# A change to a kernel

A Trainium2 kernel in raw Bass. Each change is traced through the code before it is run; then its result is given, and at the end why.

## The inputs

From the reference program:

~~~python
D_MODEL = 1024
BATCH = 1
SEQ = 512
DEPTH = 2
CHUNK = 64
Q_BLOCK = 128
D_FF = 2816
EPS = 1e-6
ROPE_BASE = 10000.0
ROPE_DIM = 32
MLA_HEADS = 8
MLA_Q_RANK = 256
MLA_KV_RANK = 128
MLA_NOPE = 64
MLA_ROPE = ROPE_DIM
MLA_V = 64
GLA_HEADS = 4
GLA_DK = 32
GLA_DV = 64
GLA_GATE_RANK = 16
GLA_TAU = 16.0
RET_HEADS = 4
RET_DK = ROPE_DIM
RET_DV = 64
MLA_WIDTH = MLA_HEADS * MLA_V
GLA_WIDTH = GLA_HEADS * GLA_DV
RET_WIDTH = RET_HEADS * RET_DV
MIX_WIDTH = MLA_WIDTH + GLA_WIDTH + RET_WIDTH
IN_SPLITS = (
    MLA_Q_RANK, MLA_KV_RANK, MLA_ROPE,
    GLA_HEADS * GLA_DK, GLA_HEADS * GLA_DK, GLA_WIDTH,
    GLA_GATE_RANK, GLA_WIDTH,
    RET_HEADS * RET_DK, RET_HEADS * RET_DK, RET_WIDTH,
    RET_WIDTH,
)
D_IN = sum(IN_SPLITS)
kernel_name = "hybrid_mla_gla_retention_macaron"
_drawn_inputs = setup_inputs
def setup_inputs(seed: int = 0) -> dict:
    key = jax.random.key(seed)
    ks = jax.random.split(key, 24)
    f32 = jnp.float32
    nrm = lambda k, shape, fan_in: jax.random.normal(k, shape, f32) * (fan_in ** -0.5)
    gain = lambda k, n: 1.0 + 0.02 * jax.random.normal(k, (DEPTH, n), f32)
    x = jax.random.normal(ks[0], (BATCH, SEQ, D_MODEL), f32)
    offset = jax.random.randint(ks[1], (BATCH, 1), 0, SEQ, dtype=jnp.int32)
    positions = offset + jnp.arange(SEQ, dtype=jnp.int32)[None, :]
    return {
        "x": x,
        "positions": positions,
        "ffn1_pre_g": gain(ks[2], D_MODEL),
        "ffn1_post_g": gain(ks[3], D_MODEL),
        "ffn1_w_gate": nrm(ks[4], (DEPTH, D_MODEL, D_FF), D_MODEL),
        "ffn1_w_up": nrm(ks[5], (DEPTH, D_MODEL, D_FF), D_MODEL),
        "ffn1_w_down": nrm(ks[6], (DEPTH, D_FF, D_MODEL), D_FF),
        "mix_pre_g": gain(ks[7], D_MODEL),
        "mix_post_g": gain(ks[8], D_MODEL),
        "w_in": nrm(ks[9], (DEPTH, D_MODEL, D_IN), D_MODEL),
        "mla_q_norm_g": gain(ks[10], MLA_Q_RANK),
        "mla_w_q_up": nrm(ks[11], (DEPTH, MLA_Q_RANK, MLA_HEADS * (MLA_NOPE + MLA_ROPE)), MLA_Q_RANK),
        "mla_kv_norm_g": gain(ks[12], MLA_KV_RANK),
        "mla_w_kv_up": nrm(ks[13], (DEPTH, MLA_KV_RANK, MLA_HEADS * (MLA_NOPE + MLA_V)), MLA_KV_RANK),
        "gla_w_gate_up": nrm(ks[14], (DEPTH, GLA_GATE_RANK, GLA_HEADS * GLA_DK), GLA_GATE_RANK),
        "gla_b_gate": 0.1 * jax.random.normal(ks[15], (DEPTH, GLA_HEADS * GLA_DK), f32),
        "gla_norm_g": gain(ks[16], GLA_DV),
        "ret_norm_g": gain(ks[17], RET_DV),
        "w_out": nrm(ks[18], (DEPTH, MIX_WIDTH, D_MODEL), MIX_WIDTH),
        "ffn2_pre_g": gain(ks[19], D_MODEL),
        "ffn2_post_g": gain(ks[20], D_MODEL),
        "ffn2_w_gate": nrm(ks[21], (DEPTH, D_MODEL, D_FF), D_MODEL),
        "ffn2_w_up": nrm(ks[22], (DEPTH, D_MODEL, D_FF), D_MODEL),
        "ffn2_w_down": nrm(ks[23], (DEPTH, D_FF, D_MODEL), D_FF),
    }
def setup_inputs(seed=0):
    import zlib
    import numpy as np
    out = dict(_drawn_inputs(seed))
    spreads = {}
    factors = {'mla_q_norm_g': 8.0,
     'mla_kv_norm_g': 7.035,
     'gla_norm_g': 14.664,
     'ret_norm_g': 15.744,
     'ffn2_pre_g': 3.818,
     'ffn2_post_g': 5.538}
    for name, (base, spread) in spreads.items():
        noise = np.random.default_rng([zlib.crc32(name.encode()), seed]).standard_normal(out[name].shape)
        drawn = base * np.exp(spread * noise) if base else spread * noise
        out[name] = __import__('jax').numpy.asarray(drawn.astype(out[name].dtype))
    for name, factor in factors.items():
        out[name] = (out[name] * factor).astype(out[name].dtype)
    return out
~~~

## The kernel

This version passes the check below. Parts that the changes do not touch are left out, as marked.

~~~python
from contextlib import ExitStack
import concourse.bass as bass
from concourse import mybir
ALU = mybir.AluOpType
ACT = mybir.ActivationFunctionType
F32 = mybir.dt.float32
F32R = mybir.dt.float32r
I32 = mybir.dt.int32
AX_X = mybir.AxisListType.X
P = 128
SEQ = 512
D = 1024
DT = D // P
DEPTH = 2
FF = 2816
FT = FF // P
CHUNK = 64
NCHUNK = SEQ // CHUNK
BLK = SEQ // P
EPS = 1e-6
TAU = 16.0
HEADS = 8
NOPE, ROPE, DV = 64, 32, 64
# ... lines 24 to 26 left out
GV = GH * DV
GATE_RANK = 16
MASKED = -3.0e38
FFN_PAIRS = FT + FT // 2
IN_PAIRS, OUT_PAIRS = 8, 4
# ... lines 32 to 37 stand in the diff
G_Q, G_KV, G_GLA, G_RET = 48, 50, 51, 52
GAINS = 53
C_ID = 0
# ... lines 41 to 44 left out
C_QDEC = C_LOW + CHUNK
C_KDEC = C_QDEC + CHUNK
C_CDEC = C_KDEC + CHUNK
# ... lines 48 to 54 stand in the diff
C2 = 0.0019350051879882812
C3 = TWO_PI - C1 - C2
ROUND = 12582912.0
DVE_STEPS = 158
ACT_STEPS = 2
def hybrid_trunk(nc, x_in, positions, stream, gains_in, w_q_up, w_kv_up, w_gate_up, b_gate, consts, out):
    ctx = ExitStack()
    with ctx:
        def sb(name, shape, dt=F32, stack=ctx):
            return stack.enter_context(nc.sbuf_tensor(name, shape, dt))
        per_layer, ahead = {}, {}
        def sem(name, times, before=0):
            made = ctx.enter_context(nc.semaphore(name))
            per_layer[made], ahead[made] = times, before
            return made
        def counter(layer):
            def due(semaphore, n):
                return layer * per_layer[semaphore] + n + ahead[semaphore]
            return due
        ps = ctx.enter_context(nc.psum_tensor("ps", [P, 8, 512], F32))
        x = sb("x", [P, DT, SEQ])
        xH = sb("xH", [P, DT, SEQ], F32R)
        xL = sb("xL", [P, DT, SEQ], F32R)
        raw = sb("raw", [P, 2, 2 * SLAB])
# ... lines 79 to 86 stand in the diff
        sq = sb("sq", [P, 2, SEQ])
        acc = sb("acc", [P, SEQ])
        ident = sb("ident", [P, P])
        ones = sb("ones", [P, 1])
        ones_row = sb("ones_row", [P, P])
        gains_all = sb("gains_all", [P, DEPTH, GAINS])
        gains = sb("gains", [P, GAINS])
        mean = sb("mean", [P, 32])
# ... lines 95 to 101 left out
        share = sb("share", [P, 2])
        with ExitStack() as hidden:
            hH = sb("hH", [P, FT, SEQ], F32R, hidden)
            hL = sb("hL", [P, FT, SEQ], F32R, hidden)
        mq = sb("mq", [P, 2, SEQ])
        ckv = sb("ckv", [P, SEQ])
        krgg = sb("krgg", [P, SEQ])
        gq = sb("gq", [P, SEQ])
        gk = sb("gk", [P, SEQ])
        rq = sb("rq", [P, SEQ])
# ... lines 112 to 118 stand in the diff
        wkv = sb("wkv", [P, HEADS * (NOPE + DV)])
        wgu = sb("wgu", [P, GH * DK])
        bias = sb("bias", [P, GH * DK])
        const = sb("const", [P, CONSTS])
        zg = sb("zg", [P, SEQ])
        eb = sb("eb", [P, SEQ])
        enb = sb("enb", [P, SEQ])
# ... lines 126 to 151 left out
        landed = [sem(f"pair_landed{i}", 16 * PAIRS // 2) for i in range(2)]
        wH_ready = sem("wH_ready", PAIRS)
# ... lines 154 to 173 stand in the diff
        hH_ready = sem("hH_ready", 2 * FT)
        hL_ready = sem("hL_ready", 2 * FT)
        dve_step = sem("dve_step", DVE_STEPS)
# ... lines 177 to 215 left out
        mixL_ready = sem("mixL_ready", 8)
# ... lines 217 to 230 left out
        turn_kept = sem("turn_kept", HEADS * BLK)
        head_done = sem("head_done", HEADS)
# ... lines 233 to 243 stand in the diff
                    sp.wait_ge(wL_ready, 2 * m + (slot - 1))
                    sp.dma_start(raw[:, slot, :], stream[2 * m + slot]).then_inc(landed[slot], 16)
            for n, k in enumerate(X_ORDER):
                sp.wait_ge(x_ready, ahead[x_ready] + DEPTH * per_layer[x_ready] - DT + n + 1)
                sp.dma_start(out[:, k, :], x[:, k, :]).then_inc(out_stored, 16)
            sp.wait_ge(out_stored, 16 * DT)
        @block.tensor
        def _(pe):
# ... lines 252 to 281 stand in the diff
                    for c in range(BLK):
                        last = mm(ps[:, bank, c * P:(c + 1) * P], rstd[:, c:c + 1].broadcast_to([P, P]), ident[:],
                                  start=True, stop=True)
                    last.then_inc(spread_ready, 1)
                def down_pair(p, slot, moving, first, last_pair):
                    pe.wait_ge(wH_ready, due(wH_ready, p + 1))
                    pe.wait_ge(wL_ready, due(wL_ready, p + 1))
                    for d in F_ORDER:
                        for j in range(2):
                            at = j * SLAB + d * P
                            h, l = moving[j]
                            last = three(ps[:, d, :], WH[:, slot, at:at + P], WL[:, slot, at:at + P], h, l,
                                         first and j == 0, last_pair and j == 1)
                        if last_pair and d != F_ORDER[-1]:
                            last.then_inc(f_ready, 1)
# ... lines 297 to 312 stand in the diff
                        pe.wait_ge(hL_ready, due(hL_ready, FT * f_stage + f + 2))
                        return [(hH[:, f + a, :], hL[:, f + a, :]) for a in range(2)]
                    for j in range(2):
                        down_pair(base + FT + j, (slot + j) % 2, hidden(j, 2 * j), j == 0, False)
                    with pe.Fori(1, FT // 4) as m:
                        for j in range(2):
                            down_pair(base + FT + 2 * m + j, (slot + j) % 2, hidden(j, 4 * m + 2 * j), False, False)
# ... lines 320 to 328 stand in the diff
                    def pair(i, banks, **kw):
                        tiles_pair(base + i, (slot + i) % 2, banks, **kw)
                    def values_pair(i, banks):
                        s = (slot + i) % 2
                        pe.wait_ge(wH_ready, due(wH_ready, base + i + 1))
                        pe.wait_ge(wL_ready, due(wL_ready, base + i + 1))
                        for b in range(BLK):
                            dst = ps[:, banks[b // 2], (b % 2) * GV:(b % 2 + 1) * GV]
                            for k in range(DT):
                                at, tok = k * GV, slice(b * P, (b + 1) * P)
                                mm(dst, xH[:, k, tok], WH[:, s, at:at + GV], start=k == 0, stop=False)
# ... lines 340 to 355 stand in the diff
                        last = mm(dst, ones_row[QK:QK + 1, :], bias[QK:QK + 1, :], start=False, stop=True)
                    last.then_inc(z_ready, 1)
                    values_pair(4, (2, 3))
                    pe.wait_ge(latent_sq, due(latent_sq, 3))
                    for c in range(BLK):
                        tok = slice(c * P, (c + 1) * P)
                        mm(ps[:, 6, c:c + 1], sq[:, 0, tok], ones[:], start=True, stop=False)
                        mm(ps[:, 6, c:c + 1], sq[:, 1, tok], ones[:], start=False, stop=True)
                        last = mm(ps[:, 6, 4 + c:5 + c], acc[:, tok], ones[:], start=True, stop=True)
                    last.then_inc(col_ready, 1)
# ... lines 366 to 374 left out
                    pe.wait_ge(rstd_ready, due(rstd_ready, norm + 2))
# ... lines 376 to 379 left out
                    last.then_inc(spread_ready, 1)
                    pair(7, (2, 3))
                    mm(ps[:, 5, :], rot, rq[:], start=True, stop=True).then_inc(rot_ready, 1)
                    pe.wait_ge(in_kept, due(in_kept, 10))
                    mm(ps[:, 0, :], rot, rk[:], start=True, stop=True).then_inc(rot_ready, 1)
                    mm(ps[0:QK, 1, :], rot[NOPE:QK, 0:QK], krgg[NOPE:QK, :], start=True, stop=True).then_inc(rot_ready, 1)
# ... lines 386 to 396 left out
                    for b in range(BLK):
                        banks = (4, 5) if b % 2 == 0 else (2, 3)
# ... lines 399 to 417 left out
                    def gr_values(b):
                        pe.wait_ge(gr_ready, due(gr_ready, b + 1))
                        for kind, (attn, state) in enumerate(((attn_g, s_gla), (attn_r, s_ret))):
                            for h in range(GH):
                                rows = slice(DV * (h % 2), DV * (h % 2 + 1))
                                bank = 2 * kind + h // 2
# ... lines 424 to 464 left out
                    def make_k(h):
# ... lines 466 to 469 left out
                        at = h * (NOPE + DV)
# ... lines 471 to 477 left out
                    for t in range(4):
                        for c in range(BLK):
                            for h in range(2):
                                at = t * 8 + 2 * c + h
# ... lines 482 to 534 left out
                    pe.wait_ge(mixL_ready, due(mixL_ready, 8))
# ... lines 536 to 544 left out
        def _(act):
            af = nc.scalar.activation
            steps = [0]
            with act.Fori(0, DEPTH) as layer:
                due = counter(layer)
                steps[0] = 0
                def link(instruction):
# ... lines 552 to 558 stand in the diff
                    af(WH[:, slot, :], raw[:, slot, :], ACT.Copy).then_inc(wH_ready, 1)
                def high_at(p):
                    high(p, p // 2, p % 2)
                def split_x(stage, p):
# ... lines 563 to 622 stand in the diff
                    act.dma_start(cos[:].bitcast(I32), positions.partition_broadcast(P)).then_inc(mix_landed, 16)
                    act.dma_start(wq[:, 0, :], w_q_up[layer, 0]).then_inc(mix_landed, 16)
                    act.dma_start(wq[:, 1, :], w_q_up[layer, 1]).then_inc(mix_landed, 16)
                    act.dma_start(wkv[:], w_kv_up[layer]).then_inc(mix_landed, 16)
                    high_at(base + 2)
                    high_at(base + 3)
                    act.wait_ge(angle_ready, due(angle_ready, 1))
                    af(cos[:], sin[:], ACT.Sin, scale=0.5).then_inc(sine_ready, 1)
                    act.wait_ge(sine_ready, due(sine_ready, 1))
                    af(sin[:], sin[:], ACT.Sin).then_inc(sine_ready, 1)
                    act.wait_ge(in_kept, due(in_kept, 3))
                    act.wait_ge(mean_ready, due(mean_ready, norm + 1))
                    for j in range(2):
                        af(sq[:, j, :], mq[:, j, :], ACT.Square).then_inc(latent_sq, 1)
                    af(acc[:], ckv[:], ACT.Square).then_inc(latent_sq, 1)
                    high_at(base + 4)
                    def keep_values(i):
                        banks = (2, 3) if i == 0 else (4, 5)
                        act.wait_ge(pair_done, due(pair_done, base + 5 + i))
                        for b in range(BLK):
                            last = af(v_tok[:, b, i * GV:(i + 1) * GV],
                                      ps[:, banks[b // 2], (b % 2) * GV:(b % 2 + 1) * GV], ACT.Copy,
                                      scale=rx_col[:, b:b + 1])
# ... lines 646 to 651 left out
                    af(kf[:], kf[:], ACT.Ln, bias=1.0).then_inc(soft_ready, 1)
# ... lines 653 to 655 left out
                    af(eb[:], ps[:, 7, :], ACT.Exp).then_inc(exp_ready, 1)
                    af(enb[:], ps[:, 7, :], ACT.Exp, scale=-1.0).then_inc(exp_ready, 1)
# ... lines 658 to 662 left out
                    for t in range(4):
                        act.wait_ge(in_kept, due(in_kept, 9 + t))
                        af(gates[t][:], gates[t][:], ACT.Silu).then_inc(gate_silu, 1)
# ... lines 666 to 668 left out
                    af(kt_gla[:].rearrange("p b f -> p (b f)"), ps[:, 6, :], ACT.Copy).then_inc(kt_kept, 1)
                    act.wait_ge(kt_psum, due(kt_psum, 2))
                    af(kt_ret[:].rearrange("p b f -> p (b f)"), ps[:, 7, :], ACT.Copy).then_inc(kt_kept, 1)
# ... lines 672 to 695 left out
                    def keep_k(h):
                        act.wait_ge(k_psum, due(k_psum, h + 1))
                        af(kT[0:NOPE, h % 2, :], ps[0:NOPE, 2, :], ACT.Copy).then_inc(k_kept, 1)
                    keep_q(0)
                    keep_k(0)
                    for t in range(4):
                        act.wait_ge(o_gated, due(o_gated, t + 1))
                        af(xH[:, 4 + t, :], o_tok[t][:], ACT.Copy).then_inc(mixH_ready, 1)
                    def exps(h, b):
                        n = h * BLK + b
                        width = (b + 1) * P
# ... lines 707 to 712 left out
                    def keep_turn(h, b):
# ... lines 714 to 717 left out
                        at = b * (b + 1) // 2 * P
                        af(probT[:, at:at + (b + 1) * P], ps[:, 5 + n % 2, 0:(b + 1) * P],
                           ACT.Copy).then_inc(turn_kept, 1)
                    for h in range(HEADS):
# ... lines 722 to 733 left out
                        if h % 2:
                            act.wait_ge(head_done, due(head_done, h + 1))
# ... lines 736 to 742 stand in the diff
        @block.vector
        def _(dve):
            tt, ts, stt = nc.vector.tensor_tensor, nc.vector.tensor_scalar, nc.vector.scalar_tensor_tensor
            steps = [0]
# ... lines 747 to 754 stand in the diff
                def link(instruction):
                    steps[0] += 1
                    instruction.then_inc(dve_step, 1)
                    dve.wait_ge(dve_step, due(dve_step, steps[0]))
                nc.vector.tensor_copy(gains[:], gains_all[:, bass.ds(layer, 1), :].rearrange("p a g -> p (a g)")).then_inc(gains_ready, 1)
                dve.wait_ge(gains_ready, due(gains_ready, 1))
                def lows(p, slot):
                    dve.wait_ge(wH_ready, due(wH_ready, p + 1))
# ... lines 763 to 779 stand in the diff
                    for j, dst in enumerate((gate, up)):
                        last = tt(dst[:], ps[:, banks[j], :], rstd_x[:], ALU.mult)
                    last.then_inc(gu_scaled, 1)
                    dve.wait_ge(silu_ready, due(silu_ready, n + 1))
# ... lines 784 to 846 stand in the diff
                    keep(1, mq[:, 1, :])
                    dve.wait_ge(pair_done, due(pair_done, base + 2))
                    keep(2, ckv)
                    keep(3, krgg, NOPE, QK + GATE_RANK)
                    dve.wait_ge(mix_landed, due(mix_landed, 16 * 7))
                    link(nc.vector.tensor_copy(sin[:], cos[:].bitcast(I32)))
                    link(ts(sin[:], sin[:], inv_freq, None, ALU.mult))
                    link(ts(cos[:], sin[:], 1.0 / TWO_PI, ROUND, ALU.mult, ALU.add))
                    link(ts(cos[:], cos[:], ROUND, None, ALU.subtract))
                    for c in (C1, C2, C3):
                        link(stt(sin[:], cos[:], -c, sin[:], ALU.mult, ALU.add))
                    ts(sin[:], sin[:], 3.1415925, -3.1415925, ALU.min, ALU.max).then_inc(angle_ready, 1)
                    dve.wait_ge(pair_done, due(pair_done, base + 3))
# ... lines 860 to 864 left out
                    ts(cos[:], cos[:], -2.0, 1.0, ALU.mult, ALU.add).then_inc(rope_ready, 1)
                    dve.wait_ge(pair_done, due(pair_done, base + 4))
# ... lines 867 to 869 left out
                    dve.wait_ge(col_ready, due(col_ready, norm + 2))
                    ts(mean[:, 0:BLK], ps[:, 6, 0:BLK], 1.0 / QR, EPS, ALU.mult, ALU.add)
                    ts(mean[:, BLK:2 * BLK], ps[:, 6, BLK:2 * BLK], 1.0 / KVR, EPS, ALU.mult, ALU.add).then_inc(mean_ready, 1)
                    dve.wait_ge(z_ready, due(z_ready, 1))
                    dve.wait_ge(soft_ready, due(soft_ready, 1))
                    stt(zg[:], ps[:, 7, :], 0.0, kf[:], ALU.min, ALU.subtract).then_inc(log_ready, 1)
# ... lines 876 to 879 left out
                    dve.wait_ge(spread_ready, due(spread_ready, norm + 2))
                    for j in range(2):
                        stt(mq[:, j, :], mq[:, j, :], gains[:, G_Q + j:G_Q + j + 1], ps[:, 6, :], ALU.mult,
                            ALU.mult).then_inc(latent_ready, 1)
                    stt(ckv[:], ckv[:], gains[:, G_KV:G_KV + 1], ps[:, 4, :], ALU.mult, ALU.mult).then_inc(latent_ready, 1)
                    dve.wait_ge(exp_ready, due(exp_ready, 3))
                    tt(kf[:], gk[:], enb[:], ALU.mult).then_inc(k_ready, 1)
                    tt(kb[:], gk[:], eb[:], ALU.mult).then_inc(k_ready, 1)
                    tt(zg[:], zg[:], gk[:], ALU.mult).then_inc(k_ready, 1)
# ... lines 889 to 920 left out
                    for b in range(BLK):
                        banks = (4, 5) if b % 2 == 0 else (2, 3)
                        dve.wait_ge(ds_ready, due(ds_ready, b + 1))
                        for c in range(2 if b < BLK - 1 else 1):
# ... lines 925 to 929 left out
                            else:
                                at = n * CHUNK + CHUNK - 1
# ... lines 932 to 966 left out
                    dve.wait_ge(spread_ready, due(spread_ready, norm + 3))
                    dve.wait_ge(gate_silu, due(gate_silu, 4))
                    dve.wait_ge(o_kept, due(o_kept, 4))
                    for t in range(4):
                        g = G_GLA if t < 2 else G_RET
                        link(stt(o_tok[t][:], o_tok[t][:], gains[:, g:g + 1], ps[:, 4 + t, :], ALU.mult, ALU.mult))
                        tt(o_tok[t][:], o_tok[t][:], gates[t][:], ALU.mult).then_inc(o_gated, 1)
                    for t in range(4):
                        dve.wait_ge(mixH_ready, due(mixH_ready, t + 1))
                        tt(xL[:, 4 + t, :], o_tok[t][:], xH[:, 4 + t, :].bitcast(F32), ALU.subtract).then_inc(mixL_ready, 1)
                    def tops(h, b):
                        n = h * BLK + b
                        width = (b + 1) * P
# ... lines 980 to 983 left out
                        ts(minus_top[:, n % 2:n % 2 + 1], top[:, n % 2:n % 2 + 1], -(QK ** -0.5), None,
                           ALU.mult).then_inc(top_ready, 1)
                    def probs(h, b):
# ... lines 987 to 990 left out
                        ts(pr, pr, share[:, n % 2:n % 2 + 1], None, ALU.mult).then_inc(prob_ready, 1)
                    for h in range(HEADS):
# ... lines 993 to 1002 left out
                        if h % 2:
                            dve.wait_ge(mixH_ready, due(mixH_ready, 4 + h // 2 + 1))
                            tt(xL[:, h // 2, :], ps[:, 7, :], xH[:, h // 2, :].bitcast(F32),
# ... lines 1006 to 1012 stand in the diff
        @block.gpsimd
        def _(pool):
            pool.wait_ge(start_ready, 1)
# ... lines 1016 to 1022 stand in the diff
                def power(norm, width):
                    pool.wait_ge(mean_ready, due(mean_ready, norm + 1))
                    nc.gpsimd.tensor_tensor(rstd[:, 0:width], mean[:, 0:width], minus_half[:, 0:width],
                                            ALU.pow).then_inc(rstd_ready, 1)
                split_x(0)
                power(0, 4)
# ... lines 1029 to 1035 stand in the diff
                pool.wait_ge(cleared, due(cleared, 1))
                power(3, 8)
                def queries(b):
# ... lines 1039 to 1054 left out
                pool.sem_inc(pool_passed)
                for j in range(2):
                    if j:
                        pool.wait_ge(kpe_copied, due(kpe_copied, 1))
                        pool.sem_inc(pool_passed)
                    nc.gpsimd.tensor_copy(kT[NOPE:QK, j, :], krgg[NOPE:QK, :]).then_inc(kpe_copied, 1)
                pool.wait_ge(kpe_copied, due(kpe_copied, 2))
                pool.sem_inc(pool_passed)
# ... lines 1063 to 1066 left out
def pack(np, inputs):
# ... lines 1068 to 1072 left out
    for l in range(DEPTH):
# ... lines 1074 to 1081 left out
        at = np.cumsum([0, 256, 128, 32, 128, 128, 256, 16, 256, 128, 128, 256, 256])
        mq, mkv, mkr, gq, gk, gv, gg, gr, rq, rk, rv, rg = (int(a) for a in at[:-1])
# ... lines 1084 to 1142 left out
~~~

## The check

Each version is built for the chip and then run in the instruction-level simulator with its race detector on. The run must end, and the outputs must be finite and agree with the reference within bounds. A version can fail by a data race, a semaphore race, a deadlock, NaN or inf, wrong values, a read of memory that it has not written, or a refusal by the build. The simulator fills memory that was never written with NaN and refuses most reads of bytes that still belong to an earlier tile.

## Change 1, to the kernel above

~~~diff
--- before.py
+++ after.py
@@ -32,6 +32,7 @@
 MIX_PAIRS = IN_PAIRS + OUT_PAIRS
 PAIRS = 2 * FFN_PAIRS + MIX_PAIRS
 SLAB = 8 * P
+SQUARES = 2 * DT - 1
 NORMS = 8
 G_PRE = (0, 16, 32)
 G_POST = (8, 24, 40)
@@ -48,7 +49,7 @@
 C_HSEL = C_CDEC + 1
 C_INV = C_HSEL + 2
 CONSTS = C_INV + 1
-X_ORDER = [1, 0, 2, 3, 4, 5, 6, 7]
+X_ORDER = [0, 1, 2, 3, 4, 5, 6, 7]
 F_ORDER = [4, 5, 6, 7, 0, 1, 2, 3]
 TWO_PI = 6.283185307179586
 C1 = 6.28125
@@ -79,8 +80,8 @@
         WH = sb("WH", [P, 2, 2 * SLAB], F32R)
         WL = sb("WL", [P, 2, 2 * SLAB], F32R)
         rstd_x = sb("rstd_x", [P, SEQ])
-        rstd_f = sb("rstd_f", [P, SEQ])
-        f0 = sb("f0", [P, SEQ])
+        f_last = sb("f_last", [P, SEQ])
+        gate3 = sb("gate3", [P, SEQ])
         gate = sb("gate", [P, SEQ])
         up = sb("up", [P, SEQ])
         xg = [gate, up]
@@ -112,7 +113,7 @@
         rk = sb("rk", [P, SEQ])
         o_tok = [gq, gk, rq, rk]
         v_tok = sb("v_tok", [P, BLK, 2 * GV])
-        gates = [gate, up, f0, rstd_f]
+        gates = [gate, up, f_last, gate3]
         cos = sb("cos", [P, SEQ])
         sin = sb("sin", [P, SEQ])
         wq = sb("wq", [P, 2, HEADS * QK])
@@ -154,20 +155,22 @@
         wL_ready = sem("wL_ready", PAIRS)
         pair_done = sem("pair_done", PAIRS, 2)
         start_landed = sem("start_landed", 0)
+        x_landed = [sem(f"x_landed{i}", 0) for i in range(4)]
         start_ready = sem("start_ready", 0)
         x_ready = sem("x_ready", 3 * DT, DT)
         gains_ready = sem("gains_ready", 1)
         xH_ready = sem("xH_ready", 3 * DT)
-        xL_ready = sem("xL_ready", 3 * DT)
+        xL0_ready = sem("xL0_ready", 3)
+        xL_ready = sem("xL_ready", 3 * (DT - 1))
         sq_ready = sem("sq_ready", 6 * DT)
-        sq_used = sem("sq_used", 6 * DT)
-        f0_ready = sem("f0_ready", 3)
+        sq_used = sem("sq_used", 3 * SQUARES)
+        f_last_kept = sem("f_last_kept", 3)
         f_ready = sem("f_ready", 3 * (DT - 1))
         col_ready = sem("col_ready", NORMS)
         mean_ready = sem("mean_ready", NORMS)
         rstd_ready = sem("rstd_ready", NORMS)
         spread_ready = sem("spread_ready", NORMS)
-        spread_kept = sem("spread_kept", 6)
+        spread_kept = sem("spread_kept", 3)
         gu_scaled = sem("gu_scaled", 2 * FT)
         silu_ready = sem("silu_ready", 2 * FT)
         h_ready = sem("h_ready", 2 * FT)
@@ -233,11 +236,15 @@
         block = ctx.enter_context(nc.Block())
         @block.sync
         def _(sp):
-            sp.dma_start(x[:], x_in).then_inc(start_landed, 16)
+            sp.dma_start(gains_all[:], gains_in.rearrange("l p g -> p l g")).then_inc(start_landed, 16)
+            sp.dma_start(raw[:, 0, :], stream[0]).then_inc(landed[0], 16)
+            for c in range(4):
+                sp.dma_start(x[:, 2 * c:2 * c + 2, :], x_in[:, 2 * c:2 * c + 2, :]).then_inc(x_landed[c], 16)
+            sp.dma_start(raw[:, 1, :], stream[1]).then_inc(landed[1], 16)
             sp.dma_start(ident[:], consts[:, C_ID:C_ID + P]).then_inc(start_landed, 16)
-            sp.dma_start(gains_all[:], gains_in.rearrange("l p g -> p l g")).then_inc(start_landed, 16)
-            for slot in range(2):
-                sp.dma_start(raw[:, slot, :], stream[slot]).then_inc(landed[slot], 16)
+            for c in range(4):
+                sp.wait_ge(x_landed[c], 16)
+                sp.sem_inc(x_ready, 2)
             with sp.Fori(1, DEPTH * PAIRS // 2) as m:
                 for slot in range(2):
                     sp.wait_ge(wH_ready, 2 * m + (slot - 1))
@@ -252,30 +259,47 @@
             mm = nc.tensor.matmul
             pe.sem_inc(pair_done, 2)
             pe.wait_ge(start_ready, 1)
-            pe.wait_ge(start_landed, 48)
+            pe.wait_ge(start_landed, 32)
             def three(dst, wh, wl, xh, xl, start, stop):
                 mm(dst, wh, xh, start=start, stop=False)
                 mm(dst, wh, xl, start=False, stop=False)
                 return mm(dst, wl, xh, start=False, stop=stop)
             with pe.Fori(0, DEPTH) as layer:
                 due = counter(layer)
-                def tiles_pair(p, slot, banks, widths=(P, P), split=None):
+                def first_pair(p, slot, banks, stage):
                     pe.wait_ge(wH_ready, due(wH_ready, p + 1))
                     pe.wait_ge(wL_ready, due(wL_ready, p + 1))
                     for n, k in enumerate(X_ORDER):
-                        if split is not None:
-                            pe.wait_ge(xH_ready, due(xH_ready, split + n + 1))
-                            pe.wait_ge(xL_ready, due(xL_ready, split + n + 1))
+                        pe.wait_ge(xH_ready, due(xH_ready, DT * stage + n + 1))
+                        for j in range(2):
+                            at = j * SLAB + k * P
+                            mm(ps[:, banks[j], :], WH[:, slot, at:at + P], xH[:, k, :], start=n == 0, stop=False)
+                            mm(ps[:, banks[j], :], WL[:, slot, at:at + P], xH[:, k, :], start=False, stop=False)
+                        if n == 0:
+                            pe.wait_ge(xL0_ready, due(xL0_ready, stage + 1))
+                        else:
+                            pe.wait_ge(xL_ready, due(xL_ready, (DT - 1) * stage + n))
+                        for j in range(2):
+                            at = j * SLAB + k * P
+                            last = mm(ps[:, banks[j], :], WH[:, slot, at:at + P], xL[:, k, :],
+                                      start=False, stop=n == DT - 1)
+                    last.then_inc(pair_done, 1)
+                def tiles_pair(p, slot, banks, widths=(P, P), spread_norm=None):
+                    pe.wait_ge(wH_ready, due(wH_ready, p + 1))
+                    pe.wait_ge(wL_ready, due(wL_ready, p + 1))
+                    for n, k in enumerate(X_ORDER):
+                        if n == DT // 2 and spread_norm is not None:
+                            spread(spread_norm, 7)
                         for j in range(2):
                             at = j * SLAB + k * P
                             last = three(ps[0:widths[j], banks[j], :], WH[:, slot, at:at + widths[j]],
                                          WL[:, slot, at:at + widths[j]], xH[:, k, :], xL[:, k, :],
                                          n == 0, n == DT - 1)
                     last.then_inc(pair_done, 1)
-                def columns(src, bank, squares):
+                def columns(bank, squares):
                     pe.wait_ge(sq_used, due(sq_used, squares))
                     for c in range(BLK):
-                        last = mm(ps[:, bank, c:c + 1], src[:, c * P:(c + 1) * P], ones[:], start=True, stop=True)
+                        last = mm(ps[:, bank, c:c + 1], acc[:, c * P:(c + 1) * P], ones[:], start=True, stop=True)
                     last.then_inc(col_ready, 1)
                 def spread(norm, bank):
                     pe.wait_ge(rstd_ready, due(rstd_ready, norm + 1))
@@ -297,16 +321,17 @@
                     last.then_inc(pair_done, 1)
                 def ffn(stage, f_stage, base, norm):
                     slot = base % 2
-                    for i in range(2):
-                        tiles_pair(base + i, (slot + i) % 2, (2 * i, 2 * i + 1),
-                                   split=DT * stage if i == 0 else None)
-                    columns(acc, 4, 2 * DT * stage + DT)
-                    spread(norm, 5)
-                    with pe.Fori(1, FT // 2) as i:
+                    first_pair(base, slot, (0, 1), stage)
+                    tiles_pair(base + 1, 1 - slot, (2, 3))
+                    columns(6, SQUARES * stage + DT)
+                    tiles_pair(base + 2, slot, (4, 5), spread_norm=norm)
+                    with pe.Fori(1, FT // 2 - 1) as i:
                         for j in range(2):
-                            pe.wait_ge(gu_scaled, due(gu_scaled, FT * f_stage + 2 * i + j - 1))
-                            tiles_pair(base + 2 * i + j, (slot + j) % 2, (2 * j, 2 * j + 1))
-                    pe.wait_ge(spread_kept, due(spread_kept, 2 * stage + 1))
+                            pe.wait_ge(gu_scaled, due(gu_scaled, FT * f_stage + 2 * i + j))
+                            tiles_pair(base + 2 * i + 1 + j, (slot + 1 + j) % 2, (2 * j, 2 * j + 1))
+                    pe.wait_ge(gu_scaled, due(gu_scaled, FT * (f_stage + 1) - 2))
+                    tiles_pair(base + FT - 1, 1 - slot, (0, 1))
+                    pe.wait_ge(spread_kept, due(spread_kept, stage + 1))
                     pe.wait_ge(gu_scaled, due(gu_scaled, FT * (f_stage + 1)))
                     def hidden(j, f):
                         pe.wait_ge(hH_ready, due(hH_ready, FT * f_stage + f + 2))
@@ -320,9 +345,17 @@
                     down_pair(base + FT + FT // 2 - 1, slot, hidden(0, FT - 2), False, True)
                     after(stage, norm + 1)
                 def after(stage, norm):
-                    pe.wait_ge(f0_ready, due(f0_ready, stage + 1))
-                    columns(acc, 0, 2 * DT * (stage + 1))
-                    spread(norm, 0)
+                    pe.wait_ge(f_last_kept, due(f_last_kept, stage + 1))
+                    pe.wait_ge(sq_used, due(sq_used, SQUARES * (stage + 1)))
+                    for c in range(BLK):
+                        mm(ps[:, 7, c:c + 1], acc[:, c * P:(c + 1) * P], ones[:], start=c == 0, stop=False,
+                           skip_group_check=True)
+                    pe.wait_ge(sq_ready, due(sq_ready, 2 * DT * (stage + 1)))
+                    for c in range(BLK):
+                        last = mm(ps[:, 7, c:c + 1], sq[:, 1, c * P:(c + 1) * P], ones[:], start=False, stop=True,
+                                  skip_group_check=True)
+                    last.then_inc(col_ready, 1)
+                    spread(norm, 7)
                 def mixer(base, norm):
                     stage = 1
                     slot = base % 2
@@ -340,16 +373,15 @@
                                 mm(dst, xH[:, k, tok], WL[:, s, at:at + GV], start=False, stop=False)
                                 last = mm(dst, xL[:, k, tok], WH[:, s, at:at + GV], start=False, stop=k == DT - 1)
                         last.then_inc(pair_done, 1)
-                    pair(0, (0, 1), split=DT * stage)
+                    first_pair(base, slot, (0, 1), stage)
                     pair(1, (2, 3), widths=(P, QK + GATE_RANK))
-                    columns(acc, 6, 2 * DT * stage + DT)
-                    spread(norm, 7)
-                    pair(2, (4, 5))
+                    columns(6, SQUARES * stage + DT)
+                    pair(2, (4, 5), spread_norm=norm)
                     pe.wait_ge(in_kept, due(in_kept, 2))
                     pair(3, (0, 1))
                     pe.wait_ge(in_kept, due(in_kept, 4))
                     pe.wait_ge(mix_landed, due(mix_landed, 16 * 7))
-                    pe.wait_ge(spread_kept, due(spread_kept, 3))
+                    pe.wait_ge(spread_kept, due(spread_kept, 2))
                     for b in range(BLK):
                         dst = ps[:, 7, b * P:(b + 1) * P]
                         mm(dst, krgg[QK:QK + GATE_RANK, b * P:(b + 1) * P], wgu[QK:QK + GATE_RANK, :], start=True, stop=False)
@@ -552,7 +584,6 @@
                     steps[0] += 1
                     instruction.then_inc(act_step, 1)
                     act.wait_ge(act_step, due(act_step, steps[0]))
-                act.wait_ge(gains_ready, due(gains_ready, 1))
                 def high(p, m, slot):
                     act.wait_ge(landed[slot], due(landed[slot], 16 * (m + 1)))
                     act.wait_ge(pair_done, due(pair_done, p - 1))
@@ -563,60 +594,64 @@
                     for n, k in enumerate(X_ORDER):
                         act.wait_ge(x_ready, due(x_ready, DT * stage + n + 1 - DT))
                         g = gains[:, G_PRE[stage] + k:G_PRE[stage] + k + 1]
-                        af(xH[:, k, :], x[:, k, :], ACT.Copy, scale=g)
-                        if n >= 2:
-                            act.wait_ge(xL_ready, due(xL_ready, DT * stage + n - 1))
-                        af(xg[n % 2][:], x[:, k, :], ACT.Copy, scale=g).then_inc(xH_ready, 1)
+                        last = af(xH[:, k, :], x[:, k, :], ACT.Copy, scale=g)
+                        if n:
+                            if n >= 3:
+                                act.wait_ge(xL_ready, due(xL_ready, (DT - 1) * stage + n - 2))
+                            last = af(xg[n % 2][:], x[:, k, :], ACT.Copy, scale=g)
+                        last.then_inc(xH_ready, 1)
                     high_at(p)
                     for n, k in enumerate(X_ORDER):
-                        square(2 * DT * stage + n, x[:, k, :])
-                def square(n, src):
+                        square(n, SQUARES * stage, x[:, k, :])
+                def square(n, used, src):
                     if n >= 2:
-                        act.wait_ge(sq_used, due(sq_used, n - 1))
+                        act.wait_ge(sq_used, due(sq_used, used + n - 1))
                     af(sq[:, n % 2, :], src, ACT.Square).then_inc(sq_ready, 1)
-                def keep_spread(norm, kept, dst, bank, scale):
+                def keep_spread(stage, norm):
                     act.wait_ge(spread_ready, due(spread_ready, norm + 1))
-                    af(dst[:], ps[:, bank, :], ACT.Copy, scale=scale).then_inc(spread_kept, 1)
+                    af(rstd_x[:], ps[:, 7, :], ACT.Copy).then_inc(spread_kept, 1)
                 def hidden(n, f):
                     act.wait_ge(gu_scaled, due(gu_scaled, n + 1))
                     af(gate[:], gate[:], ACT.Silu).then_inc(silu_ready, 1)
                     act.wait_ge(h_ready, due(h_ready, n + 1))
                     af(hH[:, f, :], up[:], ACT.Copy).then_inc(hH_ready, 1)
-                def after(stage, norm, scale, p):
+                def after(stage, p):
                     for n, d in enumerate(F_ORDER):
                         if n < DT - 1:
                             act.wait_ge(f_ready, due(f_ready, (DT - 1) * stage + n + 1))
                         else:
                             act.wait_ge(pair_done, due(pair_done, p + 1))
-                        square(2 * DT * stage + DT + n, ps[:, d, :])
-                    keep_spread(norm, 0, rstd_f, 0, scale)
+                        square(n, SQUARES * stage + DT, ps[:, d, :])
                 def ffn(stage, f_stage, base, norm):
+                    n0 = FT * f_stage
                     if stage == 0:
                         high_at(base)
+                        act.wait_ge(gains_ready, due(gains_ready, 1))
                     split_x(stage, base + 1)
-                    keep_spread(norm, 0, rstd_x, 5, 1.0)
                     high_at(base + 2)
-                    hidden(FT * f_stage, 0)
-                    slot = (base + 1) % 2
-                    with act.Fori(1, FT // 2) as i:
+                    high_at(base + 3)
+                    keep_spread(stage, norm)
+                    hidden(n0, 0)
+                    hidden(n0 + 1, 1)
+                    high_at(base + 4)
+                    hidden(n0 + 2, 2)
+                    with act.Fori(1, FT // 2 - 1) as i:
                         for j in range(2):
-                            f = 2 * i + j - 1
-                            p = base + 2 + f
-                            high(p, (base + 1 + j) // 2 + i, (base + 1 + j) % 2)
-                            hidden(FT * f_stage + f, f)
+                            f = 2 * i + 1 + j
+                            high(base + 2 + f, (base + 3 + j) // 2 + i, (base + 3 + j) % 2)
+                            hidden(n0 + f, f)
                     high_at(base + FT + 1)
-                    hidden(FT * (f_stage + 1) - 1, FT - 1)
+                    hidden(n0 + FT - 1, FT - 1)
                     with act.Fori(1, FT // 4) as m:
                         for j in range(2):
-                            p = base + FT + 2 * m + j
-                            high(p, (base + FT + j) // 2 + m, (base + FT + j) % 2)
+                            high(base + FT + 2 * m + j, (base + FT + j) // 2 + m, (base + FT + j) % 2)
                     high_at(base + FT + FT // 2 - 1)
                     if stage == 0:
                         high_at(base + FT + FT // 2)
-                    after(stage, norm + 1, 0.5, base + FFN_PAIRS - 1)
+                    after(stage, base + FFN_PAIRS - 1)
                 def mixer(base, norm):
                     split_x(1, base + 1)
-                    keep_spread(norm, 0, rstd_x, 7, 1.0)
+                    keep_spread(1, norm)
                     act.dma_start(const[:], consts).then_inc(mix_landed, 16)
                     act.dma_start(wgu[QK:QK + GATE_RANK, :], w_gate_up[layer]).then_inc(mix_landed, 16)
                     act.dma_start(bias[QK:QK + 1, :], b_gate[layer]).then_inc(mix_landed, 16)
@@ -736,7 +771,7 @@
                             af(xH[:, h // 2, :], ps[:, 7, :], ACT.Copy).then_inc(mixH_ready, 1)
                     for i in range(2, OUT_PAIRS + 1):
                         high_at(base + IN_PAIRS + i)
-                    after(1, norm + 3, 1.0, base + MIX_PAIRS - 1)
+                    after(1, base + MIX_PAIRS - 1)
                 ffn(0, 0, 0, 0)
                 mixer(FFN_PAIRS, 2)
                 ffn(2, 1, FFN_PAIRS + MIX_PAIRS, 6)
@@ -747,8 +782,7 @@
             nc.vector.memset(ones[:], 1.0)
             nc.vector.memset(ones_row[:], 1.0)
             nc.vector.memset(minus_half[:], -0.5).then_inc(start_ready, 1)
-            dve.wait_ge(start_landed, 48)
-            dve.sem_inc(x_ready, DT)
+            dve.wait_ge(start_landed, 32)
             with dve.Fori(0, DEPTH) as layer:
                 due = counter(layer)
                 steps[0] = 0
@@ -763,17 +797,21 @@
                     tt(WL[:, slot, :], raw[:, slot, :], WH[:, slot, :].bitcast(F32), ALU.subtract).then_inc(wL_ready, 1)
                 def low_at(p):
                     lows(p, p % 2)
-                def sum_squares(n0):
-                    for n in range(DT):
-                        dve.wait_ge(sq_ready, due(sq_ready, n0 + n + 1))
-                        if n:
-                            dve.wait_ge(sq_used, due(sq_used, n0 + n))
-                            tt(acc[:], acc[:], sq[:, (n0 + n) % 2, :], ALU.add).then_inc(sq_used, 1)
-                        else:
-                            nc.vector.tensor_copy(acc[:], sq[:, (n0 + n) % 2, :]).then_inc(sq_used, 1)
-                def mean_of(norm, bank, width):
+                def add_square(n, ready, used):
+                    dve.wait_ge(sq_ready, due(sq_ready, ready + n + 1))
+                    if n:
+                        dve.wait_ge(sq_used, due(sq_used, used + n))
+                        tt(acc[:], acc[:], sq[:, n % 2, :], ALU.add).then_inc(sq_used, 1)
+                    else:
+                        nc.vector.tensor_copy(acc[:], sq[:, 0, :]).then_inc(sq_used, 1)
+                def mean_of(norm, bank, scale, eps):
                     dve.wait_ge(col_ready, due(col_ready, norm + 1))
-                    ts(mean[:, 0:BLK], ps[:, bank, 0:BLK], 1.0 / width, EPS, ALU.mult, ALU.add).then_inc(mean_ready, 1)
+                    ts(mean[:, 0:BLK], ps[:, bank, 0:BLK], scale, eps, ALU.mult, ALU.add).then_inc(mean_ready, 1)
+                def low_first(stage):
+                    dve.wait_ge(xH_ready, due(xH_ready, DT * stage + 1))
+                    g = gains[:, G_PRE[stage]:G_PRE[stage] + 1]
+                    stt(xL[:, 0, :], x[:, 0, :], g, xH[:, 0, :].bitcast(F32), ALU.mult,
+                        ALU.subtract).then_inc(xL0_ready, 1)
                 def hidden(n, f, banks, first=False):
                     if not first:
                         dve.wait_ge(hL_ready, due(hL_ready, n))
@@ -784,63 +822,65 @@
                     tt(up[:], gate[:], up[:], ALU.mult).then_inc(h_ready, 1)
                     dve.wait_ge(hH_ready, due(hH_ready, n + 1))
                     tt(hL[:, f, :], up[:], hH[:, f, :].bitcast(F32), ALU.subtract).then_inc(hL_ready, 1)
-                def after(stage, norm, width):
-                    n0 = 2 * DT * stage + DT
-                    for n in range(DT):
-                        dve.wait_ge(sq_ready, due(sq_ready, n0 + n + 1))
-                        if n:
-                            dve.wait_ge(sq_used, due(sq_used, n0 + n))
-                            tt(acc[:], acc[:], sq[:, (n0 + n) % 2, :], ALU.add).then_inc(sq_used, 1)
-                        else:
-                            nc.vector.tensor_copy(acc[:], sq[:, (n0 + n) % 2, :]).then_inc(sq_used, 1)
-                        if F_ORDER[n] == 0:
-                            if stage == 1:
-                                dve.wait_ge(mixL_ready, due(mixL_ready, 8))
-                            nc.vector.tensor_copy(f0[:], ps[:, 0, :]).then_inc(f0_ready, 1)
-                    mean_of(norm, 0, D)
-                    dve.wait_ge(spread_kept, due(spread_kept, 2 * stage + 2))
+                def after(stage, norm, share):
+                    for n in range(DT - 1):
+                        add_square(n, 2 * DT * stage + DT, SQUARES * stage + DT)
+                        if F_ORDER[n] == 7:
+                            nc.vector.tensor_copy(f_last[:], ps[:, 7, :]).then_inc(f_last_kept, 1)
+                    mean_of(norm, 7, 1.0 / (D * share * share), EPS / (share * share))
+                    dve.wait_ge(spread_ready, due(spread_ready, norm + 1))
                     for n, k in enumerate(X_ORDER):
-                        src = f0[:] if k == 0 else ps[:, k, :]
-                        link(tt(acc[:], src, rstd_f[:], ALU.mult))
+                        src = f_last[:] if k == 7 else ps[:, k, :]
+                        link(tt(acc[:], src, ps[:, 7, :], ALU.mult))
                         g = G_POST[stage] + k
                         stt(x[:, k, :], acc[:], gains[:, g:g + 1], x[:, k, :], ALU.mult,
                             ALU.add).then_inc(x_ready, 1)
                         dve.wait_ge(x_ready, due(x_ready, DT * stage + n + 1))
+                        if n == 1 and stage < 2:
+                            low_first(stage + 1)
                 def ffn(stage, f_stage, base, norm):
                     n0 = FT * f_stage
                     if stage == 0:
                         low_at(base)
+                        low_first(0)
                     low_at(base + 1)
-                    sum_squares(2 * DT * stage)
-                    mean_of(norm, 4, D)
+                    for n in range(DT):
+                        add_square(n, 2 * DT * stage, SQUARES * stage)
                     low_at(base + 2)
-                    dve.wait_ge(spread_kept, due(spread_kept, 2 * stage + 1))
+                    mean_of(norm, 6, 1.0 / D, EPS)
+                    low_at(base + 3)
+                    dve.wait_ge(spread_kept, due(spread_kept, stage + 1))
                     hidden(n0, 0, (0, 1), first=True)
-                    with dve.Fori(1, FT // 2) as i:
+                    hidden(n0 + 1, 1, (2, 3))
+                    low_at(base + 4)
+                    dve.wait_ge(pair_done, due(pair_done, base + 3))
+                    hidden(n0 + 2, 2, (4, 5))
+                    with dve.Fori(1, FT // 2 - 1) as i:
                         for j in range(2):
-                            f = 2 * i + j - 1
-                            lows(base + 2 + f, (base + 1 + j) % 2)
+                            f = 2 * i + 1 + j
+                            lows(base + 2 + f, (base + 3 + j) % 2)
                             dve.wait_ge(pair_done, due(pair_done, base + f + 1))
-                            hidden(n0 + f, f, (2, 3) if j == 0 else (0, 1))
+                            hidden(n0 + f, f, (2 * j, 2 * j + 1))
                     low_at(base + FT + 1)
                     dve.wait_ge(pair_done, due(pair_done, base + FT))
-                    hidden(n0 + FT - 1, FT - 1, (2, 3))
+                    hidden(n0 + FT - 1, FT - 1, (0, 1))
                     with dve.Fori(1, FT // 4) as m:
                         for j in range(2):
                             lows(base + FT + 2 * m + j, (base + FT + j) % 2)
                     low_at(base + FT + FT // 2 - 1)
                     if stage == 0:
                         low_at(base + FT + FT // 2)
-                    after(stage, norm + 1, D)
+                    after(stage, norm + 1, 0.5)
                 def mixer(base, norm):
                     low_at(base + 1)
-                    sum_squares(2 * DT)
-                    mean_of(norm, 6, D)
+                    for n in range(DT):
+                        add_square(n, 2 * DT, SQUARES)
                     low_at(base + 2)
+                    mean_of(norm, 6, 1.0 / D, EPS)
                     low_at(base + 3)
                     def keep(bank, dst, r0=0, r1=P):
                         tt(dst[r0:r1], ps[r0:r1, bank, :], rstd_x[r0:r1, :], ALU.mult).then_inc(in_kept, 1)
-                    dve.wait_ge(spread_kept, due(spread_kept, 3))
+                    dve.wait_ge(spread_kept, due(spread_kept, 2))
                     nc.vector.tensor_copy(rx_col[:], rstd[:, 0:BLK])
                     dve.wait_ge(pair_done, due(pair_done, base + 1))
                     keep(0, mq[:, 0, :])
@@ -1006,7 +1046,7 @@
                                ALU.subtract).then_inc(mixL_ready, 1)
                     for i in range(OUT_PAIRS + 1):
                         low_at(base + IN_PAIRS + i)
-                    after(1, norm + 3, D)
+                    after(1, norm + 3, 1.0)
                 ffn(0, 0, 0, 0)
                 mixer(FFN_PAIRS, 2)
                 ffn(2, 1, FFN_PAIRS + MIX_PAIRS, 6)
@@ -1016,7 +1056,7 @@
             with pool.Fori(0, DEPTH) as layer:
                 due = counter(layer)
                 def split_x(stage):
-                    for n, k in enumerate(X_ORDER):
+                    for n, k in enumerate(X_ORDER[1:], 1):
                         pool.wait_ge(xH_ready, due(xH_ready, DT * stage + n + 1))
                         nc.gpsimd.tensor_tensor(xL[:, k, :], xg[n % 2][:], xH[:, k, :].bitcast(F32),
                                                 ALU.subtract).then_inc(xL_ready, 1)
@@ -1029,7 +1069,7 @@
                 power(1, 4)
                 split_x(1)
                 power(2, 4)
-                pool.wait_ge(spread_kept, due(spread_kept, 3))
+                pool.wait_ge(spread_kept, due(spread_kept, 2))
                 pool.sem_inc(pool_passed)
                 nc.gpsimd.memset(attn_g[:].rearrange("p h i -> p (h i)"), 0.0)
                 nc.gpsimd.memset(qx[:].rearrange("p a b h i -> p (a b h i)"), 0.0).then_inc(cleared, 1)
~~~

### Trace

1. Hunks in diff order.
- SQUARES = 2*8-1 = 15; X_ORDER becomes 0..7 and no longer starts at 1.
- rstd_f and f0 go; f_last and gate3 come, same sizes; gates list renamed.
- Semaphores: x_landed[4], xL0_ready (3), xL_ready 3*7, sq_used 3*15, f_last_kept, spread_kept 3.
- SP: x is loaded in four pieces, x_ready incremented by SP.
- PE: first_pair, spread inside tiles_pair, columns in bank 6, three pairs ahead, after() in bank 7.
- ACT: gains wait moved, split_x without xg for n=0, no rstd_f copy.
- DVE: add_square, low_first, after() reading bank 7 directly, new hidden schedule.
- Pool: split_x skips the first tile; spread_kept count 2.

2. Start. SP runs `sp.wait_ge(x_landed[c], 16)` then `sp.sem_inc(x_ready, 2)`, giving 2, 4, 6, 8. ACT's first wait is due(x_ready, 0+0+1-8) = 1-8+8 = 1, met at 2, with tiles 0 and 1 landed. n=7 needs 8. DVE's first own x_ready increment follows squares of all eight tiles, so SP's increments precede it. start_landed now counts gains and ident, 32, and PE and DVE both wait for 32. Each x piece has its own semaphore, so no partial DMA count misleads. These hold.

3. Gains. ACT dropped its wait at the loop top; is `gains` read earlier? `high_at(base)` uses raw only, and `act.wait_ge(gains_ready, ...)` stands before `split_x`. DVE's low_first(0) follows its own gains wait. Closed.

4. Square counts. Per stage ACT makes 16 squares; DVE uses 8 then 7, total 15 = SQUARES. Stage 0: first half reaches sq_used 8, and columns(6, 8) waits for that. Second half, n=7: ACT waits 8+6 = 14, reached when DVE consumed n=5, the last user of sq[:,1]. PE then reads sq[:,1] after sq_ready 16. Next stage's square 1 overwrites sq[:,1] only after x_ready, which follows col_ready from those matmuls. Consistent.

5. Bank 7 sums. `start=c == 0` clears the bits of the whole bank over all quadrants, as the Trainium skill's PSUM page states; columns 1 to 3 then overwrite, and the second set adds. The f tile in bank 7 was saved under f_last_kept, and ACT's square of it (n=3) precedes sq_used 15. Sound.

6. Scale. For share 0.5, mean is (sum/D + EPS)/0.25, and its power -0.5 gives 0.5*rstd. That equals the old scale of 0.5 in keep_spread. Right.

7. xL and xg. ACT for n=3 waits xL_ready 7*stage+1: Pool's n=1 done, whose slot xg[1] is reused. n=1 and n=2 need nothing within the stage. PE's n=1 wait is 7*stage+1, Pool's first. Tile 0 comes from low_first, after x_ready for n=1, on DVE; PE waits xL0_ready stage+1. For DVE after x tile 0 is written, the self wait on x_ready covers the read. Counts agree.

8. Normal FFN schedule. Pairs base, base+1, base+2 fill banks 0-1, 2-3, 4-5. The loop at i=1, j=0 runs pair base+3 into banks 0,1 after gu_scaled 2. hidden 0 has read banks 0,1 by then (1 suffices). j=1 runs base+4 into 2,3 at gu_scaled 3. Middle trip i=5, j=0: pair base+11 into 0,1 at 10; DVE's f=9 used (0,1), since f odd means j=0. Last: i=9, j=1 is pair base+20; then base+21 into 0,1 waits FT-2 = 20, so f=19 is read. DVE reads f=21 from (0,1). Matches.

9. What frees banks 0 and 1 at the start of a stage? DVE after(): `for n, k in enumerate(X_ORDER)` with `src = f_last[:] if k == 7 else ps[:, k, :]`. Trip n=0 reads bank 0, sets x_ready 1 of the stage. Trip n=1 reads bank 1, trip n=2 bank 2. In ACT, split_x n=0 waits only for that first x_ready, then `last = af(xH[:, k, :], ...)` and `last.then_inc(xH_ready, 1)`.

PE, already past after(), enters `first_pair(base, slot, (0, 1), stage)`. It waits wH_ready and wL_ready for its pair, both made before after() (`high_at(base + FT + FT // 2)`, `low_at(...)`). At n=0 it waits xH_ready 8*stage+1, then writes bank 0 twice and bank 1 twice, the latter with `start=n == 0`.

10. Is DVE's n=1 read of ps[:,1,:] ordered before that write? Layer 0, stage 0 to mixer: DVE raises x_ready from 8 to 9 and issues the bank 1 read. ACT sees 9, xH_ready becomes 9, PE sees 9 = 8*1+1. No wait on x_ready 10 or any DVE event after the read lies on PE's path; xL0_ready (which follows n=1) is waited on only after the four high matmuls. So the read and the write are unordered. The earlier code began with k=1, and tile 0 came from f0, so the first x_ready implied bank 1 was read and bank 0 was free. The new order breaks this. The same happens from mixer to ffn(2) and into the next layer. The Trainium skill's PSUM page makes a TensorE write and a VectorE read in one bank and quadrant a collision.

11. Another place: `link(tt(acc[:], src, ps[:, 7, :], ALU.mult))` for k below 7 takes two tensor inputs from PSUM. The Trainium skill's PSUM page allows a VectorE instruction only one; the second reads as zeros with no error reported. This would give wrong values on the chip, or a refusal if the builder checks; the printed lines do not show such a check.

12. Bank 7 otherwise: the next spread into 7 sits in the third pair, after all xH and xL, hence after all DVE reads. Bank 6 columns are likewise later. Those are ordered. Banks 2, 3 in the second pair also follow all eight tiles.

13. Weighing. The bank 1 race holds on every schedule, since no semaphore orders it, and it is met at the first stage boundary. The double PSUM operand is a second fault; it would come first only if the build refuses it. The forecast is a data race on PSUM bank 1 between DVE's after() and PE's first_pair.

Verdict before the run: it fails with a data race (chance of passing: 4 in 100).

### Result

The version was refused by the build.

~~~text
AssertionError: tensor_tensor: in0 and in1 cannot both be in PSUM; an instruction reads at most one non-scalar input from PSUM (copy one to SBUF first)
  line 778, in hybrid_trunk: @block.vector
  line 1050, in _: ffn(0, 0, 0, 0)
  line 873, in ffn: after(stage, norm + 1, 0.5)
  line 834, in after: link(tt(acc[:], src, ps[:, 7, :], ALU.mult))
~~~

## Trying a fix

Step 11 found it: `tensor_tensor: in0 and in1 cannot both be in PSUM` is its line 834, reached through 873 and 1050. One operand needs SBUF; `gate3` is free. Step 10's bank 1 race and the mixer's `keep_spread` before `high_at(base + 2)` are mended too.

~~~diff
--- before.py
+++ after.py
@@ -57,5 +57,5 @@
 C3 = TWO_PI - C1 - C2
 ROUND = 12582912.0
-DVE_STEPS = 158
+DVE_STEPS = 161
 ACT_STEPS = 2
 def hybrid_trunk(nc, x_in, positions, stream, gains_in, w_q_up, w_kv_up, w_gate_up, b_gate, consts, out):
@@ -272,11 +272,11 @@
                     for n, k in enumerate(X_ORDER):
                         pe.wait_ge(xH_ready, due(xH_ready, DT * stage + n + 1))
+                        if n == 0:
+                            pe.wait_ge(xL0_ready, due(xL0_ready, stage + 1))
                         for j in range(2):
                             at = j * SLAB + k * P
                             mm(ps[:, banks[j], :], WH[:, slot, at:at + P], xH[:, k, :], start=n == 0, stop=False)
                             mm(ps[:, banks[j], :], WL[:, slot, at:at + P], xH[:, k, :], start=False, stop=False)
-                        if n == 0:
-                            pe.wait_ge(xL0_ready, due(xL0_ready, stage + 1))
-                        else:
+                        if n:
                             pe.wait_ge(xL_ready, due(xL_ready, (DT - 1) * stage + n))
                         for j in range(2):
@@ -652,4 +652,5 @@
                 def mixer(base, norm):
                     split_x(1, base + 1)
+                    high_at(base + 2)
                     keep_spread(1, norm)
                     act.dma_start(const[:], consts).then_inc(mix_landed, 16)
@@ -660,5 +661,4 @@
                     act.dma_start(wq[:, 1, :], w_q_up[layer, 1]).then_inc(mix_landed, 16)
                     act.dma_start(wkv[:], w_kv_up[layer]).then_inc(mix_landed, 16)
-                    high_at(base + 2)
                     high_at(base + 3)
                     act.wait_ge(angle_ready, due(angle_ready, 1))
@@ -830,7 +830,8 @@
                     mean_of(norm, 7, 1.0 / (D * share * share), EPS / (share * share))
                     dve.wait_ge(spread_ready, due(spread_ready, norm + 1))
+                    link(nc.vector.tensor_copy(gate3[:], ps[:, 7, :]))
                     for n, k in enumerate(X_ORDER):
                         src = f_last[:] if k == 7 else ps[:, k, :]
-                        link(tt(acc[:], src, ps[:, 7, :], ALU.mult))
+                        link(tt(acc[:], src, gate3[:], ALU.mult))
                         g = G_POST[stage] + k
                         stt(x[:, k, :], acc[:], gains[:, g:g + 1], x[:, k, :], ALU.mult,
~~~

Each product now has at most one PSUM input. Three linked copies per layer raise `DVE_STEPS` from 158 to 161. `xL0_ready` follows the bank 1 read, so waiting on it before the first matmuls removes that race. The mixer's third pair gets its weights before ACT waits for the spread inside it, which removes a deadlock. No space is added. Left-out uses of `gate3` and the unusual accumulation in bank 7 remain the risk. Chance of passing: 77 in 100.

The patched version passed the check.

The run confirms the patched version under the check; it was not run on a chip. The `gate3` copy cures the refusal. The earlier `xL0_ready` wait and the moved `high_at(base + 2)` were not tested alone, so neither hunk is proven by the run. The patch gives up one overlap: PE's four matmuls on the first tile's high part now wait for its low part.

## Why change 1 failed

The deciding rule is in the message: an instruction reads at most one non-scalar input from PSUM. Before the change, `rstd_f[:]` in SBUF protected this product. Separately, a wait must not stand ahead of work on its own engine that the awaited event needs: ACT's `keep_spread(1, norm)` stood before the `high_at(base + 2)` that feeds the spread's pair.

On a chip. The build refuses this version, so no program exists and nothing reaches a chip.

The trace in hindsight. Step 11 quoted the right line and the right rule, but held it back because "the printed lines do not show such a check". Step 13 then ranked the race first. The message shows that this operand rule is judged while the program is made, and the check lists a refusal by the build among the ways to fail. A race needs a built program, so a certain breach of an operand rule that the build judges comes before it.

The race of steps 9 and 10 was never reached by a run of the failing version. The printed code supports it at the two stage boundaries inside a layer. The patched version waits for `xL0_ready` before the first matmuls, and that follows the bank 1 read. The words "and into the next layer" in step 10 are false. After stage 2 no weights are made ahead, since `low_at(base + FT + FT // 2)` runs only for stage 0. The next layer's first pair waits for wL_ready from `low_at(base)`, which DVE runs after all of `after`, so the bank 1 read is ordered there.

The trace also missed a circular wait in the mixer, which no run of the failing version reached either. ACT waited in `keep_spread(1, norm)` for a spread that PE issues inside pair 2, while pair 2 waited for weights that ACT made only afterwards. Step 1 listed "spread inside tiles_pair", but no later step followed that move into ACT's mixer order.

To carry over. When a change replaces an SBUF tensor operand of a VectorE instruction by a PSUM tile, check where the other tensor input lies on each trip. Two non-scalar PSUM inputs of one `tensor_tensor` are refused at build, ahead of any race in the same lines.
